# A change to a kernel

A Trainium2 kernel in raw Bass. Each change is traced through the code before it is run; then its result is given, and at the end why.

## The inputs

From the reference program:

~~~python
D_MODEL = 1024
BATCH = 1
SEQ = 1024
DEPTH = 1
MIX_WIDTH = D_MODEL
POOL_WIDTH = MIX_WIDTH // 2
SGU_WIDTH = MIX_WIDTH - POOL_WIDTH
POOL_WINDOWS = (2, 4, 8, 16)
POOL_GROUPS = len(POOL_WINDOWS)
POOL_GROUP_DIM = POOL_WIDTH // POOL_GROUPS
SGU_CHUNK = 128
SGU_HEADS = 4
SGU_HEAD_DIM = SGU_WIDTH // SGU_HEADS
IN_PROJ_WIDTH = POOL_WIDTH + 2 * SGU_WIDTH
PEER_HEADS = 8
PEER_N_KEYS = 128
PEER_N_EXPERTS = PEER_N_KEYS * PEER_N_KEYS
PEER_D_KEY = 256
PEER_HALF = PEER_D_KEY // 2
PEER_TOPK = 16
PEER_TOKEN_BLOCK = 128
N_MOD = 6
EPS = 1e-6
kernel_name = "hybrid_pool_sgu_peer_adaln"
_drawn_inputs = setup_inputs
def setup_inputs(seed: int = 0) -> dict:
    key = jax.random.key(seed)
    ks = jax.random.split(key, 20)
    f = jnp.float32
    D = D_MODEL
    L = DEPTH
    nrm = lambda k, shape, s: jax.random.normal(k, shape, f) * s
    return {
        "x": nrm(ks[0], (BATCH, SEQ, D), 1.0),
        "c": nrm(ks[1], (BATCH, D), 1.0),
        "w_ada": nrm(ks[2], (L, D, N_MOD * D), 0.5 * D ** -0.5),
        "b_ada": nrm(ks[3], (L, N_MOD * D), 0.02),
        "g_norm1": 1.0 + nrm(ks[4], (L, D), 0.05),
        "w_in": nrm(ks[5], (L, D, IN_PROJ_WIDTH), D ** -0.5),
        "w_pool": nrm(ks[6], (L, POOL_GROUPS, POOL_GROUP_DIM, POOL_GROUP_DIM), POOL_GROUP_DIM ** -0.5),
        "pool_scale": 1.0 + nrm(ks[7], (L, POOL_WIDTH), 0.1),
        "sgu_ln_g": 1.0 + nrm(ks[8], (L, SGU_WIDTH), 0.05),
        "sgu_ln_b": nrm(ks[9], (L, SGU_WIDTH), 0.02),
        "w_spatial": nrm(ks[10], (L, SGU_HEADS, SGU_CHUNK, SGU_CHUNK), SGU_CHUNK ** -0.5),
        "b_spatial": 1.0 + nrm(ks[11], (L, SGU_HEADS, SGU_CHUNK), 0.05),
        "w_out": nrm(ks[12], (L, MIX_WIDTH, D), MIX_WIDTH ** -0.5),
        "g_norm2": 1.0 + nrm(ks[13], (L, D), 0.05),
        "w_query": nrm(ks[14], (L, D, PEER_HEADS * PEER_D_KEY), D ** -0.5),
        "sub_keys": nrm(ks[15], (L, PEER_HEADS, 2, PEER_N_KEYS, PEER_HALF), PEER_HALF ** -0.5),
        "expert_down": nrm(ks[16], (L, PEER_N_EXPERTS, D), D ** -0.5),
        "expert_up": nrm(ks[17], (L, PEER_N_EXPERTS, D), PEER_HEADS ** -0.5),
        "g_final": 1.0 + nrm(ks[18], (D,), 0.05),
    }
def setup_inputs(seed=0):
    import zlib
    import numpy as np
    out = dict(_drawn_inputs(seed))
    spreads = {}
    factors = {'g_norm1': 2.98,
     'pool_scale': 2.839,
     'sgu_ln_g': 6.421,
     'sgu_ln_b': 27.971,
     'b_spatial': 4.462,
     'g_norm2': 14.271}
    for name, (base, spread) in spreads.items():
        noise = np.random.default_rng([zlib.crc32(name.encode()), seed]).standard_normal(out[name].shape)
        drawn = base * np.exp(spread * noise) if base else spread * noise
        out[name] = __import__('jax').numpy.asarray(drawn.astype(out[name].dtype))
    for name, factor in factors.items():
        out[name] = (out[name] * factor).astype(out[name].dtype)
    return out
~~~

## The kernel

This version passes the check below. Parts that the changes do not touch are left out, as marked.

~~~python
from contextlib import ExitStack
import numpy as np
import concourse.bass as bass
from concourse import mybir
F32 = mybir.dt.float32
U32 = mybir.dt.uint32
ALU = mybir.AluOpType
ACT = mybir.ActivationFunctionType
AX_X = mybir.AxisListType.X
P = 128
D = 1024
SEQ = 1024
TILES = SEQ // P
KC = D // P
HALF = 512
QUADS = 4
QROWS = P // QUADS
# ... lines 18 to 24 left out
HEADS = 8
SIDES = 2 * HEADS
KEYS = 128
TOPK = 16
# ... lines 29 to 31 left out
PAIR = 2
PAIRS = HEADS // PAIR
TURNS = TILES * PAIRS
TURN = PAIR * TOPK
GATHERS = TURN // QUADS
# ... lines 37 to 42 left out
ADA_STAGE = (0, 1, 0, 1, 0, 0)
# ... lines 44 to 47 left out
WINDOWS, MEANS, GATED, POOLED, COPY_Y, PROJECT_OUT, RESIDUAL = 21, 22, 23, 24, 25, 25, 34
# ... lines 49 to 53 left out
PREP_AT = [45, 36] + [24] * (TILES - 2)
SCALE_SLOT, ADD_SLOT, SQUARE_SLOT, PAIR_SUM_SLOT, ROOT_SLOT, NORM_SLOT = 0, 3, 5, 7, 9, 11
END_LATER = [0, 10] + [0] * (TILES - 2)
ROWS_STEP, SUM_STEP, GATE_STEP, SPREAD_STEP = 14, 15, 17, 18
ROUTE_STEPS = 19
EXP_SLOT, MOVE_SLOT = 11, 19
SIDES_BEFORE = (20, 15, 10, 5)
# ... lines 61 to 67 stand in the diff
C_OWN = C_IOTA + TOPK
C_EPS = C_OWN + QUADS
C_ALL = C_EPS + 1
def shape_constants():
# ... lines 72 to 75 left out
    out[:, C_IOTA:C_IOTA + TOPK] = np.arange(TOPK)
    out[:, C_OWN:C_OWN + QUADS] = s // QROWS == np.arange(QUADS)
# ... lines 78 to 83 left out
class Slot:
    def __init__(self, g, batch, group, column, segment):
        self.g, self.batch, self.group, self.column, self.segment = g, batch, group, column, segment
        self.tile, self.s = g // SLOTS, g % SLOTS
        self.ring = g % RING_MIX if g < LATE_SLOT else LATE_ORDER[g % RING]
        self.fill, self.before = 0, None
        self.first = self.last = self.opens = False
# ... lines 91 to 106 stand in the diff
        x.fill, x.before = fills[x.ring], last[x.ring]
        last[x.ring] = x.g
    return table, starts
TABLE, SEGMENTS = slot_table()
FIRST_SIDES = {2: 4, 3: 5}
SIDE_AT = {(ROUTE_AT[e] - SIDES_BEFORE[b]): (e, b) for e in range(2, TURNS) for b in range(4)}
def streamed(e):
    return e // PAIRS <= MIX_TILES or e % PAIRS == 0
LOAD_OF = {}
for _e in range(TURNS):
    for _b in range(4):
# ... lines 118 to 137 stand in the diff
def build(nc, x, w_ada, b_ada, columns, w_in, w_pool, pool_scale, w_spatial_t, b_spatial, w_out, g_norm2,
          sides, experts, g_final, constants, first_constants, x1_dram, out):
    with ExitStack() as ctx:
# ... lines 141 to 147 left out
        held = [weights[:, n * SIDE:(n + 1) * SIDE] for n in range(4 * (PAIRS - 1))]
# ... lines 149 to 194 left out
        top_f = sb("top_f", [P, 4, TOPK])
        sel_f = sb("sel_f", [P, 2, PAIR, TOPK])
        found = sb("found", [P, 2, PAIR, TOPK])
        best = sb("best", [P, PAIR, TOPK])
        logits = sb("logits", [P, TURN])
        expd = sb("expd", [P, TURN])
        chosen = sb("chosen", [P, 2, TURN])
        chosen_own = sb("chosen_own", [P, QUADS, 2 * TURN])
        gate = sb("gate", [P, QUADS, PAIRS * GATHERS])
# ... lines 204 to 207 left out
        top_i = sb("top_i", [P, 4, TOPK], U32)
        sel = sb("sel", [P, PAIR, TOPK], U32)
        sel_ab = sb("sel_ab", [P, 2, PAIR, TOPK], U32)
        expert_rows = sb("expert_rows", [P, QUADS, PAIRS * GATHERS], U32)
# ... lines 212 to 215 left out
        quad_rows = const[:, C_QUADS:C_QUADS + QROWS]
        iota16 = const[:, C_IOTA:C_IOTA + TOPK]
        own_group = const[:, C_OWN:C_OWN + QUADS]
# ... lines 219 to 234 left out
        sums = sb("sums", [P, 2, PAIR])
# ... lines 236 to 240 left out
        ps_wide = ctx.enter_context(nc.psum_tensor("ps_wide", [P, HALF], F32))
# ... lines 242 to 246 left out
        ps_moved, ps_pair = ps_wide[:, 0:2 * TURN], ps_wide[:, 0:QUADS]
# ... lines 248 to 310 left out
        s_wide_ps = sem("wide_bank_filled")
        s_wide_sb = sem("wide_bank_copied")
# ... lines 313 to 315 left out
        s_score_sb = sem("side_score_ready")
        s_route = sem("route_steps")
        s_exp = sem("exp_ready")
        s_placed = sem("choices_placed")
# ... lines 320 to 335 left out
        def quarter(c):
            return slice(c * QROWS, (c + 1) * QROWS)
# ... lines 338 to 348 left out
        def _(sp):
            sp.dma_start(cols[:, :], columns).then_inc(s_cols, 16)
            def load_ada(m, half):
# ... lines 352 to 355 left out
                part = ada_stage[ADA_STAGE[m]][:, 4 * half:4 * half + 4, :]
# ... lines 357 to 387 left out
            def store_out(t):
                sp.wait_ge(s_final, t + 1)
                for c in range(QUADS):
                    sp.dma_start(out_v[t, c], y[quarter(c), :, :]).then_inc(s_out, 16)
# ... lines 392 to 408 left out
            for m in (GATE1, SHIFT2, SCALE2):
                sp.dma_start(totals[m][0:1, :], b_ada[m * D:(m + 1) * D].unsqueeze(0)).then_inc(s_b_ada, 16)
# ... lines 411 to 419 left out
            for c in range(QUADS):
                at = GATE2 * D + c * QCOLS
                sp.dma_start(gate2[quarter(c), :], b_ada[at:at + QCOLS].partition_broadcast(QROWS)).then_inc(s_gate2_b, 16)
# ... lines 423 to 438 left out
            for g in range(TILES * SLOTS):
# ... lines 440 to 457 left out
                if t + 1 < TILES and s == PREP_AT[t] - 8:
                    load_x1_next(t + 1)
                if g == LATE_SLOT + 1:
                    sp.wait_ge(s_o, TILES)
                    for n in range(4 * (PAIRS - 1)):
                        sp.dma_start(held[n], sides[4 + n]).then_inc(s_held, 16)
            store_out(TILES - 1)
            sp.wait_ge(s_out, 64 * TILES)
        @block.gpsimd
        def _(pool):
            nc.gpsimd.memset(a_t[:, :, 0:HALO], 0.0).then_inc(s_halo0, 1)
            for row in (gate1, shift2, scale2):
                nc.gpsimd.memset(row[:, :], 0.0).then_inc(s_zero, 1)
# ... lines 471 to 477 stand in the diff
                    pool.wait_ge(s_free, x.before + 1)
                elif x.ring in FIRST_SIDES.values():
                    pool.wait_ge(s_score, 4)
# ... lines 481 to 485 left out
        def _(pe):
# ... lines 487 to 492 left out
            def mod_rows(m):
                pe.wait_ge(s_acc, KC * (m + 1))
                for n in range(2):
                    part = slice(n * HALF, (n + 1) * HALF)
                    if m > GATE1:
                        pe.wait_ge(s_mod, 2 * (min(m, SCALE2 + 1) - GATE1) - 1 + n)
                    nc.tensor.matmul(ps_mod[:, part], ones, totals[m][:, part], start=True, stop=True).then_inc(s_mod_ps, 1)
            def mixer(n, t):
# ... lines 501 to 508 left out
                if PROJECT_V <= n < PROJECT_V + 4:
# ... lines 510 to 517 left out
                    if k0 == 0 and t == 5:
                        pe.wait_ge(s_ssq3, QUADS)
# ... lines 520 to 544 left out
                if n == SPATIAL:
# ... lines 546 to 548 left out
                    for g in range(GROUPS):
                        part = slice(g * P, (g + 1) * P)
                        last = nc.tensor.matmul(ps_sgu[:, part], vn[:, part], w_sp_t[:, part], start=True, stop=True)
                    last.then_inc(s_sgu, 1)
                if n == POOLED:
# ... lines 554 to 556 left out
                    for g in range(GROUPS):
                        part = slice(g * P, (g + 1) * P)
# ... lines 559 to 561 left out
                if PROJECT_OUT <= n < PROJECT_OUT + 8:
                    part, half, pair = (n - PROJECT_OUT) // 4, (n - PROJECT_OUT) // 2 % 2, (n - PROJECT_OUT) % 2
# ... lines 564 to 581 left out
            def turn_h2(t, half):
                source, use = h2_next if t else h2_cur, WIDE_USE["turn", t, half]
                pe.wait_ge(s_h2, t + 1)
                if use:
                    pe.wait_ge(s_wide_sb, use)
# ... lines 587 to 590 left out
                last.then_inc(s_wide_ps, 1)
            def spread_h2(k, half):
                start, t, group = SEGMENTS[k]
# ... lines 594 to 597 left out
                pe.wait_ge(s_wide_sb, use)
                nc.tensor.matmul(ps_wide[:, :], quads[quarter(group), :],
                                 source[quarter(group), half * HALF:(half + 1) * HALF],
                                 start=True, stop=True).then_inc(s_wide_ps, 1)
            def query(e, b, half):
                n = 4 * e + b
                w_q, _ = side_weights(e, b)
                if half == 0:
                    pe.wait_ge(s_wide_sb, WIDE_USE["turn", e // PAIRS, 1] + 1)
# ... lines 607 to 610 left out
                    else:
                        pe.wait_ge(s_held, 16 * 4 * (PAIRS - 1))
                    if n >= 4:
                        pe.wait_ge(s_score_sb, n)
                    elif n >= 2:
                        pe.wait_ge(s_q_sb, n - 1)
                    elif n == 1:
# ... lines 618 to 620 left out
                for k in range(4 * half, 4 * half + 4):
                    last = nc.tensor.matmul(ps_query(n), w_q[:, k, :], h2_t[:, k, :],
                                            start=(k == 0), stop=(k == KC - 1))
                if half:
                    last.then_inc(s_q, 1)
            def scores(e, b):
                n = 4 * e + b
                _, keys = side_weights(e, b)
                pe.wait_ge(s_q_sb, n + 1)
                if n:
                    pe.wait_ge(s_score_sb, n)
# ... lines 632 to 643 stand in the diff
                    pe.wait_ge(s_scaled, x.tile)
                if x.g == 0:
                    pe.wait_ge(s_gate2, 1)
                pe.wait_ge(s_diag, x.g + 1)
                for c in range(QUADS):
                    last = nc.tensor.matmul(ps_sum[quarter(c), x.group, :], diag[:, x.ring, :],
                                            ring[x.ring][:, D + c * QCOLS:D + (c + 1) * QCOLS],
                                            start=x.first, stop=x.last, skip_group_check=True)
                last.then_inc(s_free, 1)
            def pair_sum(t):
                pe.wait_ge(s_ssq3, QUADS * (t + 1))
                pe.wait_ge(s_wide_sb, WIDE_USE["pair", t])
                nc.tensor.matmul(ps_pair, quads, stat[:, 8:12], start=True, stop=True).then_inc(s_wide_ps, 1)
            def side(e, b):
                query(e, b, 0)
                query(e, b, 1)
# ... lines 660 to 680 left out
            side(0, 0)
            side(0, 1)
            for b in range(4):
                scores(0, b)
                if b < 2:
                    side(0, b + 2)
            spread_h2(0, 0)
# ... lines 688 to 700 stand in the diff
                add_expert(x)
                for tile, n in mixer_steps(x.g):
                    mixer(n, tile)
                for what, at in WIDE_AT.items():
                    if x.g == at and what[0] == "copy":
                        spread_h2(*what[1:])
                for what, at in WIDE_AT.items():
                    if x.g == at and what[0] == "turn":
# ... lines 709 to 713 left out
                if x.g - 3 in SIDE_AT:
                    scores(*SIDE_AT[x.g - 3])
# ... lines 716 to 722 left out
        def _(act):
# ... lines 724 to 726 left out
            def mixer(n, t):
# ... lines 728 to 740 left out
                if n in (COPY_H, COPY_H + 1):
# ... lines 742 to 747 left out
                    half = n - COPY_H
                    act.wait_ge(s_tr, 2 * t + half + 1)
# ... lines 750 to 762 left out
                if n == COPY_U:
# ... lines 764 to 766 left out
                    nc.scalar.copy(u_t, ps_u).then_inc(s_u_sb, 1)
                if n == COPY_Y:
                    act.wait_ge(s_y, t + 1)
                    nc.scalar.copy(h_buf[:, 0:HALF], ps_y[:, :]).then_inc(s_ymix, 1)
            def copy_mod(m):
                row = (gate1, shift2, scale2)[m - GATE1]
                for n in range(2):
                    act.wait_ge(s_mod_ps, 2 * (m - GATE1) + 1 + n)
                    nc.scalar.copy(row[:, n * HALF:(n + 1) * HALF], ps_mod[:, n * HALF:(n + 1) * HALF]).then_inc(s_mod, 1)
# ... lines 776 to 778 left out
            def copy_h2_t(t, half):
                if t:
                    act.wait_ge(s_q, 4 * PAIRS * t)
                act.wait_ge(s_wide_ps, WIDE_USE["turn", t, half] + 1)
                nc.scalar.copy(h2_t_flat[:, half * HALF:(half + 1) * HALF], ps_wide[:, :]).then_inc(s_wide_sb, 1)
            def copy_spread(k, half):
                if k >= 2:
                    act.wait_ge(s_dots, SEGMENTS[k - 1][0])
                act.wait_ge(s_wide_ps, WIDE_USE["copy", k, half] + 1)
                nc.scalar.copy(h2_spread[k % 2][:, half * HALF:(half + 1) * HALF], ps_wide[:, :]).then_inc(s_wide_sb, 1)
            def copy_query(e, b):
                n = 4 * e + b
                act.wait_ge(s_q, n + 1)
                if n >= 2:
                    act.wait_ge(s_score, n - 1)
                nc.scalar.copy(q_t[:, n % 2, :], ps_query(n)).then_inc(s_q_sb, 1)
# ... lines 795 to 811 stand in the diff
                nc.scalar.mul(weight[:, s:s + 1], gate_flat[:, x.column:x.column + 1],
                              act_out[:, s:s + 1]).then_inc(s_weight, 1)
                act.wait_ge(s_weight, x.g + 1)
                if x.before is not None:
                    act.wait_ge(s_free, x.before + 1)
                nc.scalar.mul(diag[:, x.ring, :], quad_rows, weight[:, s:s + 1]).then_inc(s_diag, 1)
            def square3(t):
                act.wait_ge(s_added, t + 1)
                for g in range(QUADS):
                    if t or g:
                        act.wait_ge(s_ssq3, QUADS * t + g)
                    nc.scalar.activation(ps_m2[:, 0:QCOLS], y[:, g, :], ACT.Square,
                                         accum_out=stat[:, 8 + g:9 + g]).then_inc(s_ssq3, 1)
            def root3(t):
                act.wait_ge(s_wide_ps, WIDE_USE["pair", t] + 1)
                nc.scalar.activation(stat[:, 12:16], ps_pair, ACT.Sqrt, bias=eps, scale=1.0 / D).then_inc(s_wide_sb, 1)
# ... lines 828 to 840 left out
                    copy_score(0, b - 1)
                else:
                    mixer(SCALE_H, 1)
# ... lines 844 to 854 stand in the diff
                expert_weight(x)
                for tile, n in mixer_steps(x.g):
                    mixer(n, tile)
                for what, at in WIDE_AT.items():
                    if x.g - 1 == at and what[0] == "copy":
                        copy_spread(*what[1:])
                for what, at in WIDE_AT.items():
                    if x.g - 1 == at and what[0] == "turn":
                        copy_h2_t(*what[1:])
                if x.tile + 1 < TILES and x.s == PREP_AT[x.tile] + ROOT2:
                    root2(x.tile + 1)
                if x.g - 2 in SIDE_AT:
                    copy_query(*SIDE_AT[x.g - 2])
# ... lines 868 to 874 stand in the diff
                    root3(x.tile - 1)
            square3(TILES - 1)
            root3(TILES - 1)
        @block.vector
        def _(dve):
            nc.vector.memset(ones, 1.0).then_inc(s_ones, 1)
            dve.wait_ge(s_cact, 1)
            def sum_ada(m, halves=(0, 1)):
                stage, total, base = ada_stage[ADA_STAGE[m]], totals[m], KC * m
                rows = m in (GATE1, SHIFT2, SCALE2)
                for half in halves:
                    dve.wait_ge(s_ada_w[2 * ADA_STAGE[m] + half], 16 * ADA_FILL[m])
                    for k in range(4 * half, 4 * half + 4):
# ... lines 888 to 892 left out
                        if k == 0 and not rows:
                            step = nc.vector.tensor_scalar(total, stage[:, k, :], c_act[:, k:k + 1], None, ALU.mult)
                        else:
                            if k:
                                dve.wait_ge(s_acc, base + k)
                            step = nc.vector.scalar_tensor_tensor(out=total, in0=stage[:, k, :],
                                                                  scalar=c_act[:, k:k + 1], in1=total,
                                                                  op0=ALU.mult, op1=ALU.add)
                        step.then_inc(s_acc, 1)
            def mod1_columns():
                dve.wait_ge(s_mod1_ps, 2)
                nc.vector.tensor_tensor(shift1[:, :], ps_mod1[:, 0:KC], b_shift1, ALU.add).then_inc(s_mod1, 1)
                nc.vector.tensor_tensor(scale1[:, :], ps_mod1[:, KC:2 * KC], b_scale1, ALU.add).then_inc(s_mod1, 1)
                dve.wait_ge(s_mod1, 2)
                nc.vector.scalar_tensor_tensor(out=scale1[:, :], in0=scale1[:, :], scalar=1.0, in1=g1_cols,
                                               op0=ALU.add, op1=ALU.mult).then_inc(s_mod1, 1)
            def small_weights():
# ... lines 910 to 912 left out
                nc.vector.tensor_tensor(w_sp_v, w_sp_v, tril_t.unsqueeze(1).to_broadcast([P, GROUPS, P]),
                                        ALU.mult).then_inc(s_masked, 1)
                nc.vector.tensor_tensor(w_pool_sb[:, :], w_pool_sb[:, :], pool_scale_row, ALU.mult).then_inc(s_w_pool, 1)
# ... lines 916 to 922 left out
            def scale_w_out(n):
                dve.wait_ge(s_o, 1)
                dve.wait_ge(s_mod, 2)
                part = w_out_sb[:, 2 * n:2 * n + 2, :]
                nc.vector.tensor_tensor(part, part, gate1[:, :].unsqueeze(1).to_broadcast([P, 2, D]),
                                        ALU.mult).then_inc(s_scaled_w, 1)
            def gate2_rows():
                dve.wait_ge(s_mod_ps, 8)
                dve.wait_ge(s_gate2_b, 64)
                for c in range(QUADS):
                    rows = quarter(c)
                    last = nc.vector.tensor_tensor(gate2[rows, :], ps_sum[rows, c, :], gate2[rows, :], ALU.add)
                last.then_inc(s_gate2, 1)
            def pool_windows(t):
                base = 5 + 4 * (t - 1) if t else 0
# ... lines 938 to 943 left out
                nc.vector.tensor_tensor(sums_2_8[:, :, 1:end], a_t[:, :, 1:end], a_t[:, :, 0:end - 1],
                                        ALU.add).then_inc(s_windows, 1)
                dve.wait_ge(s_windows, base + 1)
                nc.vector.tensor_tensor(sums_4_16[:, :, 3:end], sums_2_8[:, 1:GROUPS, 3:end],
                                        sums_2_8[:, 1:GROUPS, 1:end - 2], ALU.add).then_inc(s_windows, 1)
                dve.wait_ge(s_windows, base + 2)
                nc.vector.tensor_tensor(sums_2_8[:, 2:GROUPS, 7:end], sums_4_16[:, 1:GROUPS - 1, 7:end],
                                        sums_4_16[:, 1:GROUPS - 1, 3:end - 4], ALU.add).then_inc(s_windows, 1)
                dve.wait_ge(s_windows, base + 3)
                nc.vector.tensor_tensor(sums_4_16[:, 2:3, 15:end], sums_2_8[:, 3:4, 15:end],
                                        sums_2_8[:, 3:4, 7:end - 8], ALU.add).then_inc(s_windows, 1)
            def pool_means(t):
                base = 5 + 4 * (t - 1) if t else 0
# ... lines 957 to 975 left out
            def residual(t):
                dve.wait_ge(s_o, t + 1)
                if t == 0:
                    dve.wait_ge(s_mod, 2)
                    for half in range(2):
                        part = slice(half * HALF, (half + 1) * HALF)
# ... lines 982 to 984 left out
                    nc.vector.tensor_tensor(h_buf[:, :], h_buf[:, :], x_buf[:, :], ALU.add).then_inc(s_x1, 1)
                    return
                for half in range(2):
                    part = slice(half * HALF, (half + 1) * HALF)
                    last = nc.vector.tensor_tensor(h_buf[:, part], ps_out[half], x_buf[:, part], ALU.add)
                last.then_inc(s_x1, 1)
            def mixer(n, t):
                if n == FACTOR1:
                    dve.wait_ge(s_ssq1, 2 * (t + 1))
                    nc.vector.reciprocal(stat[:, 2:3], stat[:, 1:2]).then_inc(s_rms1, 1)
# ... lines 995 to 999 left out
                if n == SCALE_V:
                    dve.wait_ge(s_v_root, t + 1)
                    nc.vector.reciprocal(stat[:, 7:8], stat[:, 6:7]).then_inc(s_ln, 1)
# ... lines 1003 to 1007 left out
                    nc.vector.tensor_scalar(vn, ps_v[:, :], v_mean_var[:, 0:1], stat[:, 7:8],
                                            ALU.subtract, ALU.mult).then_inc(s_vn, 1)
# ... lines 1010 to 1013 left out
                if n == GATED:
# ... lines 1015 to 1025 left out
                    nc.vector.tensor_tensor(h_buf[:, HALF:D], h_buf[:, HALF:D], u_t, ALU.mult).then_inc(s_mixed, 1)
                if n == RESIDUAL:
                    residual(t)
            def stats2(t):
# ... lines 1030 to 1034 left out
                for half in range(2):
                    last = nc.vector.bn_stats(h2_stats[:, half, :], source[:, half * HALF:(half + 1) * HALF])
# ... lines 1037 to 1040 left out
                nc.vector.scalar_tensor_tensor(out=stat[:, 3:4], in0=h2_mean_var[:, 0:1], scalar=h2_mean_var[:, 0:1],
                                               in1=h2_mean_var[:, 1:2], op0=ALU.mult, op1=ALU.add).then_inc(s_stats2, 1)
            def norm2(t):
                source, target = (h2_next, h2_next) if t else (h_buf, h2_cur)
                dve.wait_ge(s_root2, t + 1)
                nc.vector.reciprocal(stat[:, 5:6], stat[:, 4:5]).then_inc(s_norm2, 1)
                dve.wait_ge(s_norm2, 2 * t + 1)
                nc.vector.scalar_tensor_tensor(out=target[:, :], in0=source[:, :], scalar=stat[:, 5:6],
# ... lines 1049 to 1112 stand in the diff
                                v, v, top_f[:, 2 * i + e2, :].unsqueeze(1).to_broadcast([P, TOPK, TOPK]), ALU.mult)
# ... lines 1114 to 1147 stand in the diff
                    dve.wait_ge(s_wide_sb, WIDE_USE["copy", x.segment, 1] + 1)
                down = ring[x.ring][:, 0:D]
                nc.vector.tensor_tensor_reduce(down, down, h2_spread[x.segment % 2], 1.0, 0.0, ALU.mult, ALU.add,
                                               act_in[:, x.g % TURN:x.g % TURN + 1]).then_inc(s_dots, 1)
            def take_h2(t):
                dve.wait_ge(s_h2, t + 1)
                dve.wait_ge(s_wide_ps, max(WIDE_USE["copy", k, 1] + 1 for k in range(len(SEGMENTS))
                                           if SEGMENTS[k][0] <= t * SLOTS))
                nc.vector.tensor_copy(h2_cur[:, :], h2_next[:, :]).then_inc(s_h2c, 1)
            def scale_sums(t):
                dve.wait_ge(s_free, SLOTS * (t + 1))
                if t + 1 < TILES:
                    dve.wait_ge(s_h2c, t + 1)
                elif t:
                    dve.wait_ge(s_out, 64 * t)
                nc.vector.tensor_tensor(y, ps_sum[:, :, :], gate2[:, :].unsqueeze(1).to_broadcast([P, QUADS, QCOLS]),
                                        ALU.mult).then_inc(s_scaled, 1)
            def add_residual2(t):
                dve.wait_ge(s_scaled, t + 1)
                dve.wait_ge(s_x1f, 64 * (t + 1))
                nc.vector.tensor_tensor(y, y, x1_fin, ALU.add).then_inc(s_added, 1)
            def normalize(t):
                dve.wait_ge(s_wide_sb, WIDE_USE["pair", t] + 1)
                nc.vector.reciprocal(stat[:, 16:20], stat[:, 12:16]).then_inc(s_rms3, 1)
# ... lines 1172 to 1197 left out
            nc.vector.scalar_tensor_tensor(out=scale2[:, :], in0=scale2[:, :], scalar=1.0, in1=h2_cur[:, :],
                                           op0=ALU.add, op1=ALU.mult).then_inc(s_gain2, 1)
            dve.wait_ge(s_gain2, 1)
            norm2(0)
# ... lines 1202 to 1210 stand in the diff
                if x.tile and x.s == SCALE_SLOT:
                    scale_sums(x.tile - 1)
                if x.tile and x.s == ADD_SLOT + END_LATER[x.tile]:
# ... lines 1214 to 1216 left out
                if x.g in SCALE_W_SLOTS:
                    scale_w_out(SCALE_W_SLOTS.index(x.g))
                for tile, n in mixer_steps(x.g):
                    mixer(n, tile)
                if x.tile + 1 < TILES and x.s == PREP_AT[x.tile] + STATS2:
                    stats2(x.tile + 1)
                if x.tile + 1 < TILES and x.s == PREP_AT[x.tile] + NORM2:
                    norm2(x.tile + 1)
# ... lines 1225 to 1233 stand in the diff
            add_residual2(TILES - 1)
            normalize(TILES - 1)
def kernel(x, c, w_ada, b_ada, g_norm1, w_in, w_pool, pool_scale, sgu_ln_g, sgu_ln_b, w_spatial, b_spatial,
# ... lines 1237 to 1239 left out
    rows = np.ascontiguousarray
# ... lines 1241 to 1244 left out
    key_sides = np.transpose(np.asarray(sub_keys)[0].reshape(SIDES, KEYS, P), (0, 2, 1))
    arrays = {
        "x": rows(x),
        "w_ada": rows(np.transpose(np.asarray(w_ada)[0].reshape(P, 2, 4, N_MOD, D), (3, 1, 0, 2, 4))),
# ... lines 1249 to 1270 left out
~~~

## The check

Each version is built for the chip and then run in the instruction-level simulator with its race detector on. The run must end, and the outputs must be finite and agree with the reference within bounds. A version can fail by a data race, a semaphore race, a deadlock, NaN or inf, wrong values, a read of memory that it has not written, or a refusal by the build. The simulator fills memory that was never written with NaN and refuses most reads of bytes that still belong to an earlier tile. The race detector takes semaphore waits and drains, with what follows from them, as order. Queue order serves between TensorE's matmuls and transposes, except in the row-tile case below; on another engine it does not order a compute instruction's write after an earlier compute instruction's read, whatever the distance. It also counts as data races, when nothing orders them, two engines on one PSUM bank and 32-partition quadrant, reads included; two matmuls from different row tiles of one tiling mode into one bank and quadrant; and two Pool instructions in which different Q7 cores both read or both write the same 16 partitions, the cores being counted from each operand's start partition. A wait on an engine's compute instruction covers its earlier compute instructions. Most reads of SBUF or PSUM bytes last written under another tensor's name are refused, padding included.

## Change 1, to the kernel above

~~~diff
--- before.py
+++ after.py
@@ -61,7 +61,12 @@
 ROUTE_AT = [None, 2, 28, 50, 74, 98]
 for _t in range(1, TILES):
     ROUTE_AT += [SLOTS * _t + s for s in (2, 28, 68, 94)][:2 if _t == TILES - 1 else 4]
-BATCHES = [((0,), (1,), (2,), (3,))] + [((0, 1), (2, 3))] * (TILES - 1)
+ROUTINGS = [(0, (0,)), (0, (1,))] + [(e, tuple(range(PAIR))) for e in range(1, TURNS)]
+HEAD_GATHERS = TOPK // QUADS
+BATCHES = [((0,), (1,), (2,), (3,), (4,))]
+BATCHES += [((PAIRS * t + 1, PAIRS * t + 2), (PAIRS * t + 3, PAIRS * t + 4)) for t in range(1, TILES)]
+def head_range(heads, each):
+    return slice(heads[0] * each, (heads[-1] + 1) * each)
 C_IDENT = 0
 C_QUADS = C_IDENT + P
 C_IOTA = C_QUADS + P
@@ -91,16 +96,17 @@
 def slot_table():
     table, starts = [], []
     for t in range(TILES):
-        for n, turns in enumerate(BATCHES[t]):
+        for n, routings in enumerate(BATCHES[t]):
             for group in range(QUADS):
                 starts.append((len(table), t, group))
-                for q in turns:
-                    for i in range(GATHERS):
-                        x = Slot(len(table), turns, group, (group * PAIRS + q) * GATHERS + i, len(starts) - 1)
-                        x.first = n == 0 and group % 2 == 0 and q == turns[0] and i == 0
-                        x.last = n == len(BATCHES[t]) - 1 and q == turns[-1] and i == GATHERS - 1
-                        x.opens = group == 0 and q == turns[0] and i == 0
-                        table.append(x)
+                of_group = [(ROUTINGS[r][0] % PAIRS, i) for r in routings
+                            for i in range(GATHERS)[head_range(ROUTINGS[r][1], HEAD_GATHERS)]]
+                for m, (q, i) in enumerate(of_group):
+                    x = Slot(len(table), routings, group, (group * PAIRS + q) * GATHERS + i, len(starts) - 1)
+                    x.first = n == 0 and group % 2 == 0 and m == 0
+                    x.last = n == len(BATCHES[t]) - 1 and m == len(of_group) - 1
+                    x.opens = group == 0 and m == 0
+                    table.append(x)
     fills, last = [0] * RING, [None] * RING
     for x in table:
         fills[x.ring] += 1
@@ -118,20 +124,22 @@
         if streamed(_e) and (_e or _b < 2):
             LOAD_OF[_e, _b] = len(LOAD_OF)
 def wide_bank_uses():
-    uses = [(-5, ("turn", 0, 0)), (-4, ("turn", 0, 1)), (-3, ("copy", 0, 0)), (-2, ("copy", 0, 1)), (-1, ("moved", 0))]
+    uses = [(-6, ("turn", 0, 0)), (-5, ("turn", 0, 1)), (-4, ("copy", 0, 0)), (-3, ("copy", 0, 1))]
+    uses += [(r - 2, ("moved", r)) for r in range(2)]
     for k in range(1, len(SEGMENTS)):
-        uses += [(SEGMENTS[k - 1][0] + 1 + 2 * half, ("copy", k, half)) for half in range(2)]
+        step = 1 if SEGMENTS[k][0] - SEGMENTS[k - 1][0] <= HEAD_GATHERS else 2
+        uses += [(SEGMENTS[k - 1][0] + 1 + step * half, ("copy", k, half)) for half in range(2)]
     for t in range(1, TILES):
         uses += [(SLOTS * (t - 1) + PREP_AT[t - 1] + TURN_H2 + 2 * half, ("turn", t, half)) for half in range(2)]
         uses += [(SLOTS * t + PAIR_SUM_SLOT + END_LATER[t], ("pair", t - 1))]
     uses += [(SLOTS * TILES, ("pair", TILES - 1))]
-    taken = {g + i for g, _ in uses for i in range(2)}
+    taken = {g + i for g, _ in uses for i in range(2 if g >= TURN else 1)}
     for e in range(1, TURNS):
         g = ROUTE_AT[e] + MOVE_SLOT
-        while g in taken or g + 1 in taken:
+        while g in taken or (g + 1 in taken and g >= TURN):
             g += 1
         taken |= {g, g + 1}
-        uses += [(g, ("moved", e))]
+        uses += [(g, ("moved", e + 1))]
     uses.sort()
     return {what: n for n, (_, what) in enumerate(uses)}, {what: g for g, what in uses}
 WIDE_USE, WIDE_AT = wide_bank_uses()
@@ -471,7 +479,7 @@
             pool.wait_ge(s_acc, N_MOD * KC)
             for x in TABLE:
                 if x.opens:
-                    pool.wait_ge(s_placed, x.tile * PAIRS + x.batch[-1] + 1)
+                    pool.wait_ge(s_placed, x.batch[-1] + 1)
                 if x.g == LATE_SLOT:
                     pool.wait_ge(s_o, TILES)
                 if x.before is not None:
@@ -632,12 +640,15 @@
                 else:
                     pe.wait_ge(s_mod1, 3)
                 nc.tensor.matmul(ps_s, q_t[:, n % 2, :], keys, start=True, stop=True).then_inc(s_score, 1)
-            def move_choices(e):
-                pe.wait_ge(s_route, ROUTE_STEPS * (e + 1))
-                pe.wait_ge(s_wide_sb, WIDE_USE["moved", e])
+            def move_choices(r):
+                pe.wait_ge(s_route, ROUTE_STEPS * (r + 1))
+                pe.wait_ge(s_wide_sb, WIDE_USE["moved", r])
                 own = chosen_own[:, :, :].rearrange("p g (e i j) -> p j (g e) i", e=2, j=QUADS)
+                moved = ps_moved.rearrange("p (x i) -> p x i", i=GATHERS)
+                part = head_range(ROUTINGS[r][1], HEAD_GATHERS)
                 for j in range(QUADS):
-                    last = nc.tensor.matmul(ps_moved[quarter(j), :], quad_rows, own[:, j, :, :], start=True, stop=True)
+                    last = nc.tensor.matmul(moved[quarter(j), :, part], quad_rows, own[:, j, :, part],
+                                            start=True, stop=True)
                 last.then_inc(s_wide_ps, 1)
             def add_expert(x):
                 if x.s == 0 and x.tile:
@@ -688,13 +699,13 @@
             spread_h2(0, 1)
             mixer(TURN_H, 1)
             mod_rows(GATE2)
-            for b in range(2):
-                side(1, b)
-                scores(1, b)
+            move_choices(0)
+            side(1, 0)
+            scores(1, 0)
             for n in range(TURN_H + 1, MIX_HEAD):
                 mixer(n, 1)
-            move_choices(0)
-            for b in range(2, 4):
+            move_choices(1)
+            for b in range(1, 4):
                 side(1, b)
                 scores(1, b)
             for x in TABLE:
@@ -795,17 +806,18 @@
             def copy_score(e, b):
                 act.wait_ge(s_score, 4 * e + b + 1)
                 if e:
-                    act.wait_ge(s_route, ROUTE_STEPS * (e - 1) + 2)
+                    act.wait_ge(s_route, ROUTE_STEPS * e + 2)
                 nc.scalar.copy(score[:, b, :], ps_s).then_inc(s_score_sb, 1)
-            def exp_logits(e):
-                act.wait_ge(s_route, ROUTE_STEPS * e + 10)
-                nc.scalar.activation(expd[:, :], logits[:, :], ACT.Exp).then_inc(s_exp, 1)
+            def exp_logits(r):
+                part = head_range(ROUTINGS[r][1], TOPK)
+                act.wait_ge(s_route, ROUTE_STEPS * r + 10)
+                nc.scalar.activation(expd[:, part], logits[:, part], ACT.Exp).then_inc(s_exp, 1)
             def expert_weight(x):
                 s = x.g % TURN
                 if x.g == 0:
                     act.wait_ge(s_gate2, 1)
                 if x.opens:
-                    act.wait_ge(s_wide_sb, WIDE_USE["moved", x.tile * PAIRS + x.batch[-1]] + 1)
+                    act.wait_ge(s_wide_sb, WIDE_USE["moved", x.batch[-1]] + 1)
                 act.wait_ge(s_dots, x.g + 1)
                 nc.scalar.activation(act_out[:, s:s + 1], act_in[:, s:s + 1], ACT.Gelu).then_inc(s_gelu, 1)
                 act.wait_ge(s_gelu, x.g + 1)
@@ -844,11 +856,12 @@
             copy_score(0, 3)
             copy_spread(0, 0)
             copy_spread(0, 1)
+            exp_logits(0)
             for n in range(SCALE_H + 1, MIX_HEAD):
                 mixer(n, 1)
             for b in range(4):
-                if b == 2:
-                    exp_logits(0)
+                if b == 1:
+                    exp_logits(1)
                 copy_query(1, b)
                 copy_score(1, b)
             for x in TABLE:
@@ -868,7 +881,7 @@
                 if x.g - 4 in SIDE_AT:
                     copy_score(*SIDE_AT[x.g - 4])
                 if x.g - EXP_SLOT in ROUTE_AT:
-                    exp_logits(ROUTE_AT.index(x.g - EXP_SLOT))
+                    exp_logits(ROUTE_AT.index(x.g - EXP_SLOT) + 1)
                 if x.tile and x.s == SQUARE_SLOT + END_LATER[x.tile]:
                     square3(x.tile - 1)
                 if x.tile and x.s == ROOT_SLOT + END_LATER[x.tile]:
@@ -1049,64 +1062,68 @@
                                                in1=scale2[:, :], op0=ALU.mult, op1=ALU.mult).then_inc(s_norm2, 1)
                 dve.wait_ge(s_norm2, 2 * t + 2)
                 nc.vector.tensor_tensor(target[:, :], target[:, :], shift2[:, :], ALU.add).then_inc(s_h2, 1)
-            def route_step(n, e):
-                exp_v = expd[:, :].rearrange("p (h k) -> p h k", h=PAIR)
-                base = ROUTE_STEPS * e
+            def route_step(n, r):
+                e, heads = ROUTINGS[r]
+                part, flat = head_range(heads, 1), head_range(heads, TOPK)
+                own_sides = range(2 * heads[0], 2 * heads[-1] + 2)
+                exp_v = expd[:, :].rearrange("p (h k) -> p h k", h=PAIR)[:, part, :]
+                base = ROUTE_STEPS * r
                 if n == 0:
-                    dve.wait_ge(s_score_sb, 4 * (e + 1))
-                    for b in range(4):
+                    dve.wait_ge(s_score_sb, 4 * e + own_sides[-1] + 1)
+                    for b in own_sides:
                         last = nc.vector.max(top_s[:, b, 0:8], score[:, b, :])
                     last.then_inc(s_route, 1)
                     return
                 dve.wait_ge(s_route, base + n)
                 if n == 1:
-                    for b in range(4):
+                    for b in own_sides:
                         nc.vector.max_index(top_i[:, b, 0:8], top_s[:, b, 0:8], score[:, b, :])
                         last = nc.vector.match_replace(score2[:, b, :], top_s[:, b, 0:8], score[:, b, :], LOWEST)
                 elif n == 2:
-                    for b in range(4):
+                    for b in own_sides:
                         last = nc.vector.max(top_s[:, b, 8:16], score2[:, b, :])
                 elif n == 3:
-                    for b in range(4):
+                    for b in own_sides:
                         last = nc.vector.max_index(top_i[:, b, 8:16], top_s[:, b, 8:16], score2[:, b, :])
                 elif n == 4:
-                    nc.vector.tensor_copy(top_f[:, :, :], top_i[:, :, :])
+                    rows = head_range(heads, 2)
+                    nc.vector.tensor_copy(top_f[:, rows, :], top_i[:, rows, :])
                     s_v4 = top_s[:, :, :].rearrange("p (h e) k -> p h e k", e=2)
-                    for i in range(PAIR):
+                    for i in heads:
                         last = nc.vector.tensor_tensor(
                             cand[:, i, :].rearrange("p (a b) -> p a b", a=TOPK),
                             s_v4[:, i, 0, :].unsqueeze(2).to_broadcast([P, TOPK, TOPK]),
                             s_v4[:, i, 1, :].unsqueeze(1).to_broadcast([P, TOPK, TOPK]), ALU.add)
                 elif n == 5:
-                    for i in range(PAIR):
+                    for i in heads:
                         last = nc.vector.max(best[:, i, 0:8], cand[:, i, :])
                 elif n == 6:
-                    for i in range(PAIR):
+                    for i in heads:
                         nc.vector.max_index(sel[:, i, 0:8], best[:, i, 0:8], cand[:, i, :])
                         last = nc.vector.match_replace(cand2[:, i, :], best[:, i, 0:8], cand[:, i, :], LOWEST)
                 elif n == 7:
-                    for i in range(PAIR):
+                    for i in heads:
                         last = nc.vector.max(best[:, i, 8:16], cand2[:, i, :])
                 elif n == 8:
-                    for i in range(PAIR):
+                    for i in heads:
                         last = nc.vector.max_index(sel[:, i, 8:16], best[:, i, 8:16], cand2[:, i, :])
                 elif n == 9:
-                    nc.vector.tensor_single_scalar(sel_ab[:, 0, :, :], sel[:, :, :], 4, ALU.logical_shift_right)
-                    nc.vector.tensor_single_scalar(sel_ab[:, 1, :, :], sel[:, :, :], TOPK - 1, ALU.bitwise_and)
+                    nc.vector.tensor_single_scalar(sel_ab[:, 0, part, :], sel[:, part, :], 4, ALU.logical_shift_right)
+                    nc.vector.tensor_single_scalar(sel_ab[:, 1, part, :], sel[:, part, :], TOPK - 1, ALU.bitwise_and)
                     last = nc.vector.tensor_tensor(
-                        logits[:, :].rearrange("p (h k) -> p h k", h=PAIR),
-                        best[:, :, :], best[:, :, 0:1].to_broadcast([P, PAIR, TOPK]), ALU.subtract)
+                        logits[:, :].rearrange("p (h k) -> p h k", h=PAIR)[:, part, :],
+                        best[:, part, :], best[:, part, 0:1].to_broadcast([P, len(heads), TOPK]), ALU.subtract)
                 elif n == 10:
-                    last = nc.vector.tensor_copy(sel_f[:, :, :, :], sel_ab[:, :, :, :])
+                    last = nc.vector.tensor_copy(sel_f[:, :, part, :], sel_ab[:, :, part, :])
                 elif n == 11:
-                    for i in range(PAIR):
+                    for i in heads:
                         for e2, onehot in enumerate((cand, cand2)):
                             last = nc.vector.tensor_tensor(
                                 onehot[:, i, :].rearrange("p (k a) -> p k a", a=TOPK),
                                 sel_f[:, e2, i, :].unsqueeze(2).to_broadcast([P, TOPK, TOPK]),
                                 iota16.unsqueeze(1).to_broadcast([P, TOPK, TOPK]), ALU.is_equal)
                 elif n == 12:
-                    for i in range(PAIR):
+                    for i in heads:
                         for e2, onehot in enumerate((cand, cand2)):
                             v = onehot[:, i, :].rearrange("p (k a) -> p k a", a=TOPK)
                             last = nc.vector.tensor_tensor(
@@ -1114,34 +1131,42 @@
                 elif n == 13:
                     for e2, onehot in enumerate((cand, cand2)):
                         last = nc.vector.tensor_reduce(
-                            found[:, e2, :, :].rearrange("p h k -> p (h k)"),
-                            onehot[:, :, :].rearrange("p h (k a) -> p (h k) a", a=TOPK), AX_X, ALU.add)
+                            found[:, e2, part, :].rearrange("p h k -> p (h k)"),
+                            onehot[:, part, :].rearrange("p h (k a) -> p (h k) a", a=TOPK), AX_X, ALU.add)
                 elif n == ROWS_STEP:
                     last = nc.vector.scalar_tensor_tensor(
-                        out=chosen[:, 0, :],
-                        in0=found[:, 0, :, :].rearrange("p h k -> p (h k)"), scalar=float(KEYS),
-                        in1=found[:, 1, :, :].rearrange("p h k -> p (h k)"), op0=ALU.mult, op1=ALU.add)
+                        out=chosen[:, 0, flat],
+                        in0=found[:, 0, part, :].rearrange("p h k -> p (h k)"), scalar=float(KEYS),
+                        in1=found[:, 1, part, :].rearrange("p h k -> p (h k)"), op0=ALU.mult, op1=ALU.add)
                 elif n == SUM_STEP:
-                    dve.wait_ge(s_exp, e + 1)
-                    last = nc.vector.tensor_reduce(sums[:, 0, :], exp_v, AX_X, ALU.add)
+                    dve.wait_ge(s_exp, r + 1)
+                    last = nc.vector.tensor_reduce(sums[:, 0, part], exp_v, AX_X, ALU.add)
                 elif n == SUM_STEP + 1:
-                    last = nc.vector.reciprocal(sums[:, 1, :], sums[:, 0, :])
+                    last = nc.vector.reciprocal(sums[:, 1, part], sums[:, 0, part])
                 elif n == GATE_STEP:
                     last = nc.vector.tensor_tensor(
-                        chosen[:, 1, :].rearrange("p (h k) -> p h k", h=PAIR), exp_v,
-                        sums[:, 1, :].unsqueeze(2).to_broadcast([P, PAIR, TOPK]), ALU.mult)
-                elif n == SPREAD_STEP:
+                        chosen[:, 1, :].rearrange("p (h k) -> p h k", h=PAIR)[:, part, :], exp_v,
+                        sums[:, 1, part].unsqueeze(2).to_broadcast([P, len(heads), TOPK]), ALU.mult)
+                elif n == SPREAD_STEP and len(heads) == PAIR:
                     both = chosen[:, :, :].rearrange("p e s -> p (e s)")
                     last = nc.vector.tensor_tensor(
                         chosen_own[:, :, :], both.unsqueeze(1).to_broadcast([P, QUADS, 2 * TURN]),
                         own_group.unsqueeze(2).to_broadcast([P, QUADS, 2 * TURN]), ALU.mult)
+                elif n == SPREAD_STEP:
+                    for e2 in range(2):
+                        last = nc.vector.tensor_tensor(
+                            chosen_own[:, :, e2 * TURN + flat.start:e2 * TURN + flat.stop],
+                            chosen[:, e2, flat].unsqueeze(1).to_broadcast([P, QUADS, TOPK]),
+                            own_group.unsqueeze(2).to_broadcast([P, QUADS, TOPK]), ALU.mult)
                 last.then_inc(s_route, 1)
-            def place_choices(e):
-                dve.wait_ge(s_wide_ps, WIDE_USE["moved", e] + 1)
+            def place_choices(r):
+                e, heads = ROUTINGS[r]
+                part = head_range(heads, HEAD_GATHERS)
+                dve.wait_ge(s_wide_ps, WIDE_USE["moved", r] + 1)
                 moved = ps_moved.rearrange("p (g e i) -> p e g i", g=QUADS, e=2)
-                columns = slice(e % PAIRS * GATHERS, (e % PAIRS + 1) * GATHERS)
-                nc.vector.tensor_copy(expert_rows[:, :, columns], moved[:, 0, :, :]).then_inc(s_placed, 1)
-                nc.vector.tensor_copy(gate[:, :, columns], moved[:, 1, :, :]).then_inc(s_wide_sb, 1)
+                columns = slice(e % PAIRS * GATHERS + part.start, e % PAIRS * GATHERS + part.stop)
+                nc.vector.tensor_copy(expert_rows[:, :, columns], moved[:, 0, :, part]).then_inc(s_placed, 1)
+                nc.vector.tensor_copy(gate[:, :, columns], moved[:, 1, :, part]).then_inc(s_wide_sb, 1)
             def dot(x):
                 dve.wait_ge(s_row[x.ring], 16 * x.fill)
                 if x.g == SEGMENTS[x.segment][0]:
@@ -1202,9 +1227,10 @@
             sum_ada(GATE2, (0,))
             mixer(FACTOR1, 1)
             sum_ada(GATE2, (1,))
-            for n in range(ROUTE_STEPS):
-                route_step(n, 0)
-            place_choices(0)
+            for r in range(2):
+                for n in range(ROUTE_STEPS):
+                    route_step(n, r)
+                place_choices(r)
             gate2_rows()
             for x in TABLE:
                 dot(x)
@@ -1225,9 +1251,9 @@
                 for e in range(1, TURNS):
                     n = x.g - ROUTE_AT[e]
                     if 0 <= n < ROUTE_STEPS:
-                        route_step(n, e)
-                    if x.g - 1 == WIDE_AT["moved", e]:
-                        place_choices(e)
+                        route_step(n, e + 1)
+                    if x.g - 1 == WIDE_AT["moved", e + 1]:
+                        place_choices(e + 1)
                 if x.tile + 1 < TILES and x.s == SLOTS - 1:
                     take_h2(x.tile + 1)
             scale_sums(TILES - 1)
~~~

### Trace

1. Hunks in order.
- Constants: `ROUTINGS` splits turn 0 into r=0 (head 0) and r=1 (head 1). Turn e≥1 becomes r=e+1, 33 routings in all. `BATCHES` and `head_range` follow.
- `slot_table`: tile 0 opens with two 16-slot batches, and segments 0..7 have 4 slots.
- `wide_bank_uses`: new order and spacing on the `ps_wide` bank, with "moved" keyed by r.
- Pool: the `s_placed` threshold.
- `move_choices(r)`: part-column matmuls into `ps_moved`.
- PE prologue: new order of moves, sides and mixers.
- ACT: `copy_score`, `exp_logits` and `expert_weight` thresholds, plus the prologue.
- DVE: `route_step` and `place_choices` by head slice, the prologue, and the loop's e+1.

2. Slot table. HEAD_GATHERS is 16/4 = 4. Batch (0,) gives i=0..3 for four groups, slots 0..15. Batch (1,) gives i=4..7, slots 16..31. Batch (2,) is turn 1, slots 32..63, and (4,) ends at 127. Tile 1 takes r=5..8, which are turns 4..7; tile 7 takes r=29..32, which are turns 28..31. The column is `(group * PAIRS + q) * GATHERS + i`, so each of 128 columns is used once.

3. Accumulation flags. `x.first` holds at slot 0 (group 0) and slot 8 (group 2), each the first matmul of its bank. Group 1 at slot 4 has start False and finds cleared bits, so it overwrites, as the Trainium skill's PSUM page states for a matmul without `first_mm`. Batch (1,) has n=1 and adds. Group 2's start at slot 8 clears the second bank only: QCOLS is 256, so two groups fill 2 KiB. No partial sum is lost.

4. Wide-bank order. The sorted uses are turn 0,1; copy(0) 2,3; moved 0 at 4; moved 1 at 5; copy(1) 6,7. PE issues turns, `spread_h2(0, 0)`, `spread_h2(0, 1)`, `move_choices(0)`, `move_choices(1)`, then the loop: the same order. Copies sit at slots 1,2; 5,6; 9,10; 13,14; 17,18; 21,22; 25,26; 29,30, then 33,35. Moved 2 begins at 2+19=21, skips 21 and 22, and lands on 23. At -1 stands only a "moved", so ACT's `x.g - 1 == at` at slot 0 starts no copy.

5. Does spacing of one slot deadlock? PE slot 2 waits for the copy of the use at slot 1, which ACT makes in slot 2 after `expert_weight(2)`; that needs dot 2 only. ACT slot 3 copies half 1 after dot 3. DVE's `dot(4)` then waits for it. For k=2, ACT slot 6 waits `s_dots` ≥ 4, already met. At 22/23/25: ACT slot 23 copies, PE slot 23 moves, DVE slot 24 places, PE slot 25 spreads. Every wait points to the same or an earlier slot.

6. Are `s_wide_sb` increments from ACT and DVE ordered? Each PE use waits for `s_wide_sb` ≥ its number, and each consumer waits for `s_wide_ps` of that use. The two semaphores alternate, so only one increment can meet each value.

7. Prologue dependencies, r=0. DVE step 0 waits `s_score_sb` ≥ 2, then runs to step 9 (`s_route` 10). ACT's `exp_logits(0)` follows `copy_spread(0, 1)` and needs only that 10. Step 15 waits `s_exp` ≥ 1. PE's move waits 19 and `s_wide_sb` 4; place waits `s_wide_ps` 5. `mod_rows(GATE2)` before it needs sums that DVE finishes before routing. No cycle.

8. Prologue, r=1. DVE step 0 waits `s_score_sb` ≥ 4. ACT runs its tile 1 mixers, `copy_query(1, 0)`, `copy_score(1, 0)` (`s_route` ≥ 21) and `exp_logits(1)` (≥ 29). Could PE's mixers after `scores(1, 0)` block ACT mixers that precede `copy_query(1, 0)`? The old code already had `scores(1, 0)` before those PE mixers, and that score needs `copy_query(1, 0)`, so ACT's mixers cannot need them. PE then waits `s_route` ≥ 38 with `scores(1, 0)` done; DVE needs `s_exp` 2, which ACT gives before `copy_query(1, 1)`. It closes. PE mixer and SP load lines are left out.

9. Score reuse. `copy_score(e, b)` waits `19 * e + 2`. The previous turn is routing e, whose steps 0 and 1 are the last readers of `score`. For e=1 that is 21: r=1 has read sides 2,3, and r=0 has read 0,1 earlier. For e=2 it is 40, met at DVE slot 3, before ACT slot 12.

10. Route slices. r=0 touches sides 0,1, r=1 sides 2,3. `top_f` rows are 0:2 and 2:4; `cand`, `best`, `sel`, `found`, `logits`, `expd` and `sums` split by head. Within a routing each step from 1 on waits `base + n`. `logits` is free since DVE waited `s_exp` ≥ 2.

11. Spread and move. For head 0, `chosen_own` columns 0:16 and 32:48 are written; for head 1, 16:32 and 48:64. `own` index is e·32+i·4+j, so part 0:4 reads exactly 0..15 of each half. Unwritten columns are not touched. Output `moved[quarter(j), :, part]` is 32 partitions × 8 × 4, rhs 128 × 8 × 4, lhsT 128 × 32: 32 fp32 columns in one bank, each j in its own quadrant. `place_choices` reads the same four i of each (g, e). The operands are legal.

12. Is `ps_moved` safe between r=0 and r=1? PE's second move waits `s_wide_sb` ≥ 5, the increment on DVE's `gate` copy, which covers the earlier `expert_rows` copy. So bank access is exclusive.

13. Pool reads versus `place_choices(1)`. Gathers 0..15 read columns with i 0..3; the placement writes i 4..7. At slot 16 pool waits `s_placed` ≥ 2, at 32 ≥ 3 (placed at DVE slot 24). Turn 4 rewrites q=0 near slot 94, after DVE's `s_row` waits for slots 0..31. `gate` is likewise freed through `s_diag` in PE before that move.

14. Loop dispatch. DVE uses `route_step(n, e + 1)` and `WIDE_AT["moved", e + 1]`; ACT uses index + 1. For turn 1, step 9 is at slot 11, exp at 13, the sum at 17, the spread at 20 and the move at 23. PE's dispatch of moves is in omitted lines 716 to 722, left unjudged. Turn 31 is routing 32 near slot 943, before its batch (31, 32) opens at 960.

15. Weighing. No printed line shows a race, cycle or unwritten read. The riskiest access is the partial-bank second move into `ps_wide`, closed by `pe.wait_ge(s_wide_sb, WIDE_USE["moved", r])`; next is the reordered prologue, closed by `exp_logits(1)` coming before `copy_query(1, 1)`. The forecast is a pass.

Verdict before the run: it passes the check (chance of passing: 85 in 100).

### Result

The version passed the check. It also gave the right result on a Trainium2 chip.

## Why change 1 passed

A near version deadlocked:

~~~text
DeadlockException: Deadlock detected!
simulate(): machine quiescent with 37 timeline(s) still parked — deadlock:
  Core 0: DVE waits for PL, PL waits for DVE.
  Core 0: DVE is stuck at I-22655 (EventSemaphore, just before kernel.py:1175): expert_row2_landed (Sem182) is 80 and must be >= 96. PL I-515 (DMACopy, kernel.py:489) would add 16, but comes 2 instructions after I-512, where PL is stuck; 134 more instructions would add to it.
  Core 0: PL is stuck at I-512 (EventSemaphore, just before kernel.py:489): choices_placed (Sem178) is 2 and must 
~~~

From that version to this one:

~~~diff
--- before.py
+++ after.py
@@ -134,8 +134,8 @@
         uses += [(SLOTS * t + PAIR_SUM_SLOT + END_LATER[t], ("pair", t - 1))]
     uses += [(SLOTS * TILES, ("pair", TILES - 1))]
-    taken = {g + i for g, _ in uses for i in range(2)}
+    taken = {g + i for g, _ in uses for i in range(2 if g >= TURN else 1)}
     for e in range(1, TURNS):
         g = ROUTE_AT[e] + MOVE_SLOT
-        while g in taken or g + 1 in taken:
+        while g in taken or (g + 1 in taken and g >= TURN):
             g += 1
         taken |= {g, g + 1}
~~~

The tightest place is turn 1's placement. Its routing (r=2) ends with the spread at slot 20, so the search for its move starts at 2 + 19 = 21. Batch (2,) opens at slot 32 behind `pool.wait_ge(s_placed, x.batch[-1] + 1)`, which is 3.

The four-slot segments put copies at 21, 22, 25, 26, 29 and 30, then 33 and 35. The near version reserved two slots for each use and also demanded `g + 1` free. Then 24, 28 and 32 fail on their next slot, and the first fit is 37, so DVE places at slot 38. DVE must first pass the dot of slot 32, whose gather Pool will not issue before the placement.

The message shows this cycle: `choices_placed` is 2 and `expert_row2_landed` is 80 where 96 is needed, with Pool's pending copy owing the 16. The dot is likely that of slot 32; the ring constants are not printed.

Here `range(2 if g >= TURN else 1)` and `(g + 1 in taken and g >= TURN)` drop the second slot below 32. The move falls at 23 and the placement at DVE slot 24, eight slots before the opening. The deciding rule comes from the code: a placement must precede, in DVE's order, the first dot that depends on it. The message confirms it.

The trace in hindsight. The forecast was right. Steps 4 and 13 decide it together: "lands on 23", then "at 32 ≥ 3 (placed at DVE slot 24)". That is the order whose loss deadlocks the near version. Step 5 adds that copies one slot apart do not block. Step 15 named the second partial move and the prologue as riskiest, though the narrow margin lay in the slot search.

Recounted and holding: 33 routings, waits 21, 29, 38 and 40, 32 columns per one-head move, slots 943 and 960. 

Step 14 left PE's dispatch of moves to omitted lines, and step 8 left PE mixer and SP load lines; step 13's freeing of `gate` also leans on that dispatch. The pass settles these doubts for the simulator, and the chip run also gave the right result.

To carry over. When a change shortens the segments that share one PSUM bank, recompute the slot that the search gives each routing's move. Check that its placement on DVE comes before the first slot whose gather waits for it.
